# A change to a kernel

A Trainium2 kernel in raw Bass. Each change is traced through the code before it is run; then its result is given, and at the end why.

## The inputs

From the reference program:

~~~python
D_MODEL = 1024
BATCH = 1
SEQ = 1024
DEPTH = 2
HEAD_DIM = 64
ROPE_THETA = 500000.0
ROT_DIM = HEAD_DIM // 4
GRID_W = 64
EPS = 1e-6
NEG_INF = -1e30
QBLK = 128
A_HEADS = 3 * D_MODEL // (4 * HEAD_DIM)
A_WIDTH = A_HEADS * HEAD_DIM
A_PATTERNS = ((128, 1), (512, 4), (2048, 16))
B_GROUP_DIM = 64
B_GROUPS = D_MODEL // (4 * B_GROUP_DIM)
B_WIDTH = B_GROUPS * B_GROUP_DIM
B_CHUNK = 128
EVEN_IN = 3 * A_WIDTH + 2 * B_WIDTH
C_HEADS = D_MODEL // (2 * HEAD_DIM)
C_Q_RANK = D_MODEL // 4
C_KV_RANK = D_MODEL // 8
C_NOPE = HEAD_DIM
C_ROPE = HEAD_DIM // 2
C_V = HEAD_DIM
D_HEADS = D_MODEL // (2 * HEAD_DIM)
D_KV_HEADS = 2
D_GROUP = D_HEADS // D_KV_HEADS
D_THETA = 10000.0
ODD_IN = C_Q_RANK + C_KV_RANK + C_ROPE + (D_HEADS + 2 * D_KV_HEADS) * HEAD_DIM
N_EXPERTS = 16
EC_FACTOR = 2
EXPERT_FF = 512
DEPTH_2 = 1
CTX_LEN = 256
ATTN_WIDTH = D_MODEL // 2
N_Q_HEADS = ATTN_WIDTH // HEAD_DIM
N_KV_HEADS = N_Q_HEADS // 4
Q_PER_KV = N_Q_HEADS // N_KV_HEADS
WINDOW = 128
def setup_inputs(seed=0):
    out = dict(first_inputs(seed))
    for name, value in second_inputs(seed + 1).items():
        if name != "x":
            out[name + "_2"] = value
    return out
def setup_inputs(seed=0):
    import zlib
    import numpy as np
    out = dict(_drawn_inputs(seed))
    spreads = {}
    factors = {'norm_mix': 3.118,
     'even_gmlp_norm': 4.011,
     'even_b_spatial': 4.119,
     'odd_cq_norm': 8.0,
     'odd_ckv_norm': 8.0,
     'odd_dq_norm': 8.0,
     'odd_dk_norm': 8.0,
     'final_norm': 2.789,
     'ctx_2': 4.941,
     'norm1_g_2': 3.662,
     'sink_2': 8.0,
     'decay_w0_2': 3.373,
     'decay_w2_2': 3.79,
     'k_k_2': 64.0,
     'lnx_w_2': 64.0,
     'lnx_b_2': 200.0,
     'norm2_g_2': 8.0}
    for name, (base, spread) in spreads.items():
        noise = np.random.default_rng([zlib.crc32(name.encode()), seed]).standard_normal(out[name].shape)
        drawn = base * np.exp(spread * noise) if base else spread * noise
        out[name] = jnp.asarray(drawn.astype(out[name].dtype))
    for name, factor in factors.items():
        out[name] = (out[name] * factor).astype(out[name].dtype)
    return out
~~~

## The kernel

This version passes the check below. Parts that the changes do not touch are left out, as marked.

~~~python
from contextlib import ExitStack, contextmanager
import numpy as np
import concourse.bass as bass
from concourse import mybir
F32 = mybir.dt.float32
F32R = mybir.dt.float32r
U32 = mybir.dt.uint32
ALU = mybir.AluOpType
ACT = mybir.ActivationFunctionType
AX = mybir.AxisListType
P = 128
D = 1024
S = 1024
TILES = S // P
KT = D // P
# ... lines 16 to 18 left out
BANK = 512
# ... lines 20 to 22 left out
N_EXPERTS, CAP, FF = 16, 128, 512
CTX = 256
LNX_EPS = 1e-5 * 64
RW_CH = 4
T_ALL = CTX + S
CHUNK = 64
PARTS = [(0, 0), (0, 1), (1, 0)]
# ... lines 30 to 43 left out
def stage(nc, *names):
    STAGES[0] += 1
    sems = [nc.alloc_semaphore(f"{n}_s{STAGES[0]}") for n in names]
    with nc.Block(no_gpsimd_drain=True) as block:
        yield (block, *sems)
    nc.clear_and_free_semaphores(sems)
    nc.all_engine_barrier()
class Chip:
    def __init__(self, nc, dram):
        self.nc, self.dram, self.n = nc, dram, 0
        self.psum = nc.alloc_psum_tensor("psum", [P, 8, BANK], F32)
        self.dump = None
    def at(self, name, kb, shape, dt=F32):
        self.n += 1
        nbytes = int(np.prod(shape[1:])) * 4
        assert ARENA + kb * KB + nbytes <= 229344, (name, kb, shape)
        return self.nc.alloc_sbuf_tensor_at(f"{name}_{self.n}", shape, dt, offset=ARENA + int(kb * KB))
def bcast(ap, shape):
    return ap.to_broadcast(shape)
def load(c, pairs, small=False):
    with stage(c.nc, "tables_loaded") as (block, loaded):
        @block.sync
        def _(sp):
            for dst, src in pairs:
                sp.dma_start(dst, src, allow_slow_non_contiguous=small).then_inc(loaded, 16)
            sp.wait_ge(loaded, 16 * len(pairs))
def norm_rows(c, src, dst, tiles, gain, scr):
# ... lines 71 to 74 left out
    with stage(nc, "gain_loaded", "squares_summed", "roots_taken", "rows_scaled", "dve_step") as (
            block, gain_loaded, summed, roots, scaled, dve_step):
        @block.sync
        def _(sp):
            sp.dma_start(gain_b[:], gain.partition_broadcast(P)).then_inc(gain_loaded, 16)
            sp.wait_ge(gain_loaded, 16)
        @block.scalar
        def _(act):
            for t in range(tiles):
                if t >= 2:
                    act.wait_ge(summed, t - 1)
                act.activation(sq[:, t % 2], src[:, t], ACT.Square, accum_out=st[:, 0, t:t + 1]).then_inc(summed, 1)
            act.wait_ge(summed, tiles)
            act.activation(st[:, 1], st[:, 0], ACT.Sqrt, scale=1.0 / D, bias=c.eps[:, 0:1]).then_inc(roots, 1)
        @block.vector
        def _(dve):
# ... lines 91 to 94 left out
            for t in range(tiles):
                dve.scalar_tensor_tensor(dst[:, t], src[:, t], st[:, 2, t:t + 1], gain_b[:],
                                         ALU.mult, ALU.mult).then_inc(scaled, 1)
            dve.wait_ge(scaled, tiles)
def transposes(c, groups):
    nc, ps = c.nc, c.psum
    n = len(groups)
    with stage(nc, "block_transposed", "act_copied", "dve_copied") as (block, done, act_copied, dve_copied):
        @block.tensor
        def _(pe):
            for i, (srcs, dst, _, _) in enumerate(groups):
                if i >= 8:
                    pe.wait_ge(act_copied if i % 2 else dve_copied, (i - 8) // 2 + 1)
                w = dst.shape[0]
                for j, s in enumerate(srcs):
                    last = pe.transpose(ps[0:w, i % 8, j * P:(j + 1) * P], s, c.ident[:])
                last.then_inc(done, 1)
        def copy(i, eng):
            srcs, dst, scale, shift = groups[i]
# ... lines 114 to 120 left out
        def _(act):
            for i in range(1, n, 2):
                src, dst, scale, shift = copy(i, act)
                if scale is None:
                    act.activation(dst, src, ACT.Copy).then_inc(act_copied, 1)
                else:
                    act.activation(dst, src, ACT.Identity, bias=shift, scale=scale).then_inc(act_copied, 1)
        @block.vector
        def _(dve):
            for i in range(0, n, 2):
                src, dst, scale, shift = copy(i, dve)
                if scale is None:
                    dve.tensor_copy(dst, src).then_inc(dve_copied, 1)
                else:
                    dve.tensor_scalar(dst, src, scale, shift, ALU.mult, ALU.add).then_inc(dve_copied, 1)
def rows_to_cols(c, rows, cols, tiles, chunks, col0=0, scale=None, shift=None):
    groups = []
    for half in range(0, tiles, 4):
# ... lines 139 to 145 left out
def cols_in_parts(c, rows, cols, tiles, chunks, turned, scale=None, shift=None):
    ps = c.psum
    groups = [(h, k) for h in range(0, tiles, 4) for k in range(chunks)]
    with stage(c.nc, "block_transposed", "value_ready", "high_ready", "low_ready") as (block, done, value, high, low):
        @block.tensor
        def _(pe):
            for i, (h, k) in enumerate(groups):
                if i >= 8:
                    pe.wait_ge(low if scale is None else value, i - 7)
                for j in range(min(4, tiles - h)):
                    last = pe.transpose(ps[:, i % 8, j * P:(j + 1) * P], rows[:, h + j, k * P:(k + 1) * P],
                                        c.ident[:])
                last.then_inc(done, 1)
# ... lines 159 to 164 left out
        def _(act):
            for i in range(len(groups)):
                k, n, src, hi, _ = place(i)
                act.wait_ge(done, i + 1)
                if scale is not None:
                    if i >= 2:
                        act.wait_ge(low, i - 1)
                    act.activation(src, ps[:, i % 8, 0:n], ACT.Identity, bias=shift[:, k:k + 1],
                                   scale=scale[:, k:k + 1]).then_inc(value, 1)
                    act.wait_ge(value, i + 1)
                act.activation(hi, src, ACT.Copy).then_inc(high, 1)
        @block.vector
        def _(dve):
            for i in range(len(groups)):
                _, _, src, hi, lo = place(i)
                dve.wait_ge(high, i + 1)
                dve.tensor_tensor(lo, src, hi.bitcast(F32), ALU.subtract).then_inc(low, 1)
def linear(c, kt, units, weights, ring, evacuate):
    nc, ps = c.nc, c.psum
    on_act, act_evacuate, dve_evacuate = evacuate
    before = {u: sum(1 for v in range(u) if on_act(v) == on_act(u)) for u in range(len(units))}
# ... lines 186 to 188 left out
    with stage(nc, "unit_summed", "act_evacuated", "dve_evacuated", *names) as (
            block, summed, act_evac, dve_evac, *loaded):
        @block.sync
        def _(sp):
            for w, pairs in enumerate(weights):
                if w >= slots:
                    sp.wait_ge(summed, last_use[w - slots] + 1)
                dst, src = pairs(ring[w % slots])
                sp.dma_start(dst, src).then_inc(loaded[w % slots], 16)
        @block.tensor
        def _(pe):
            for u, (w, operands, shape) in enumerate(units):
                if weights:
                    pe.wait_ge(loaded[w % slots], 16 * (w // slots + 1))
# ... lines 203 to 210 left out
        def _(act):
            for u, (_, _, shape) in enumerate(units):
                if on_act(u):
                    act.wait_ge(summed, u + 1)
                    act_evacuate(u, act, ps[0:shape[0], u % 8, 0:shape[1]]).then_inc(act_evac, 1)
        @block.vector
        def _(dve):
            for u, (_, _, shape) in enumerate(units):
                if not on_act(u):
                    dve.wait_ge(summed, u + 1)
                    dve_evacuate(u, dve, ps[0:shape[0], u % 8, 0:shape[1]]).then_inc(dve_evac, 1)
# ... lines 222 to 226 left out
        weights.append(lambda slot, a=a, b=b: (slot[:, :, 0:b - a], w_rows[:, :, a:b]))
# ... lines 228 to 239 left out
def attention(c, works, scale, tiles_kb, widths, sink=None):
    nc, ps = c.nc, c.psum
    n = len(works)
    biased = works[0][3] is not None
    at = lambda name, off, shape: c.at(name, tiles_kb + off, shape)
# ... lines 245 to 248 left out
    with stage(nc, "scores_ready", "max_ready", "probs_ready", "probs_turned", "act_turned", "dve_turned",
# ... lines 250 to 256 left out
        def _(pe):
            def scores(i):
                q, pieces, _, _, _, _ = works[i]
# ... lines 260 to 265 left out
            def turn(i):
                m = len(works[i][2])
                pe.wait_ge(probs_ready, i + 1)
                if i >= 1:
                    pe.wait_ge(act_turned, i)
# ... lines 271 to 274 left out
                last.then_inc(turned, 1)
            def weigh(i):
                v = works[i][2]
                pe.wait_ge(act_turned, i + 1)
# ... lines 279 to 293 left out
        def _(act):
            def probs(i):
                w = widths(i)
                act.wait_ge(max_ready, i + 1)
                if i >= 2:
                    act.wait_ge(turned, i - 1)
# ... lines 300 to 307 left out
            for i in range(n):
                if i + 1 < n:
                    probs(i + 1)
                act.wait_ge(turned, i + 1)
# ... lines 312 to 314 left out
                act.activation(pt_b[:, i % 2, 0:m, :].rearrange("p a b -> p (a b)"), PT(0)[:, 0:m * P],
                               ACT.Copy).then_inc(act_turned, 1)
        @block.vector
        def _(dve):
# ... lines 319 to 344 left out
            for i in range(n):
# ... lines 346 to 349 left out
                dve.wait_ge(turned, i + 1)
# ... lines 351 to 359 left out
def even_mixer(c, x, w):
    nc, dram = c.nc, c.dram
# ... lines 362 to 377 left out
    with stage(nc, "dve_step") as (block, dve_step):
        @block.vector
        def _(dve):
            step = Step(dve, dve_step)
            cos = c.rope_cos[:, :, 0:8].unsqueeze(2).to_broadcast([P, TILES, 24, 8])
            sin = c.rope_sin[:, :, 0:8].unsqueeze(2).to_broadcast([P, TILES, 24, 8])
            rope(step, dve, heads[:, :, :, 0:8], heads[:, :, :, 8:16], cos, sin, [t[:] for t in tmp])
# ... lines 385 to 388 left out
    ag = c.at("mix_rows", 118, [P, TILES, D])
# ... lines 390 to 411 left out
    ps = c.psum
    with stage(nc, "mixed", "gated") as (block, mixed, gated):
        @block.tensor
        def _(pe):
            for g in range(G):
                pe.matmul(ps[:, g, :].rearrange("p (t e) -> p t e", e=64), wsT[:, g], vv[:, :, g, :],
                          start=True, stop=True).then_inc(mixed, 1)
        @block.vector
        def _(dve):
            for g in range(G):
                dve.wait_ge(mixed, g + 1)
                dve.scalar_tensor_tensor(ag[:, :, A_WIDTH + g * 64:A_WIDTH + (g + 1) * 64],
                                         ps[:, g, :].rearrange("p (t e) -> p t e", e=64), bs[:, g:g + 1],
                                         u[:, :, g * 64:(g + 1) * 64], ALU.add, ALU.mult).then_inc(gated, 1)
# ... lines 426 to 428 left out
def group_norm_rows(c, x, gain, tiles, groups, width, kb):
    sq = c.at("squares", kb, [P, tiles, groups, width])
    st = c.at("stats", kb + tiles * groups * width * 4 / KB, [P, 3, tiles, groups])
    with stage(c.nc, "sums_ready", "roots_ready", "dve_step") as (block, sums, roots, dve_step):
        @block.vector
        def _(dve):
            step = Step(dve, dve_step)
            step(dve.tensor_tensor(sq[:], x, x, ALU.mult))
            dve.tensor_reduce(st[:, 0], sq[:], AX.X, ALU.add).then_inc(sums, 1)
            dve.wait_ge(roots, 1)
            step(dve.reciprocal(st[:, 2], st[:, 1]))
            step(dve.tensor_tensor(x, x, st[:, 2].unsqueeze(3).to_broadcast([P, tiles, groups, width]), ALU.mult))
            step(dve.tensor_tensor(x, x, gain, ALU.mult))
        @block.scalar
        def _(act):
            act.wait_ge(sums, 1)
            act.activation(st[:, 1], st[:, 0], ACT.Sqrt, scale=1.0 / width, bias=c.eps[:, 0:1]).then_inc(roots, 1)
# ... lines 446 to 452 left out
def experts(c, x, layer):
    nc, dram, ps = c.nc, c.dram, c.psum
    hn = c.at("h_rows", 38, [P, TILES, D])
    hT = c.at("h_cols", 70, [P, KT, S])
    norm_rows(c, x, hn, TILES, dram["norm_ffn"][layer], 102)
# ... lines 458 to 465 left out
    gates = c.at("gates", 4.5, [P, N_EXPERTS])
    tokens = c.at("tokens", 4.625, [P, N_EXPERTS], U32)
    h_dram, x_dram = dram["h_scratch"], dram["x_scratch"]
    with stage(nc, "stored", "router_loaded", "logits_ready", "max_off", "exp_ready", "aff_ready", "turned",
               "best_ready", "best_turned", "dve_step") as (
            block, stored, router_loaded, logits_ready, max_off, exp_ready, aff_ready, turned, best_ready,
            best_turned, dve_step):
        @block.sync
        def _(sp):
            sp.dma_start(wr[:], dram["moe_w_router"][layer].rearrange("(k p) e -> p k e", p=P))\
              .then_inc(router_loaded, 16)
            sp.dma_start(h_dram.rearrange("(t p) d -> p t d", p=P), hn[:]).then_inc(stored, 16)
            sp.dma_start(x_dram.rearrange("(t p) d -> p t d", p=P), x[:]).then_inc(stored, 16)
            sp.wait_ge(stored, 32)
        @block.tensor
        def _(pe):
# ... lines 482 to 488 left out
            for t in range(TILES):
                last = pe.transpose(ps[0:16, 1 + t // 4, (t % 4) * P:(t % 4 + 1) * P], lg[:, t], c.ident[:])
            last.then_inc(turned, 1)
            pe.wait_ge(best_ready, 1)
            pe.transpose(ps[:, 3, 0:16], best[:], c.ident[0:16, 0:16])
            pe.transpose(ps[:, 3, 16:32], bestf[:], c.ident[0:16, 0:16]).then_inc(best_turned, 1)
        @block.scalar
        def _(act):
            act.wait_ge(max_off, 1)
            act.activation(lg[:], lg[:], ACT.Exp).then_inc(exp_ready, 1)
        @block.vector
        def _(dve):
            step = Step(dve, dve_step)
            flat = ps[:, 0, 0:128].rearrange("p (t e) -> p t e", e=16)
            wide = lambda a: a.unsqueeze(2).to_broadcast([P, TILES, 16])
            dve.wait_ge(logits_ready, 1)
            step(dve.tensor_reduce(sm[:, 0], flat, AX.X, ALU.max))
            dve.tensor_tensor(lg[:], flat, wide(sm[:, 0]), ALU.subtract).then_inc(max_off, 1)
            dve.wait_ge(exp_ready, 1)
            step(dve.tensor_reduce(sm[:, 0], lg[:], AX.X, ALU.add))
            step(dve.reciprocal(sm[:, 1], sm[:, 0]))
            dve.tensor_tensor(lg[:], lg[:], wide(sm[:, 1]), ALU.mult).then_inc(aff_ready, 1)
            dve.wait_ge(turned, 1)
            step(dve.tensor_copy(aff[:], ps[0:16, 1:3, :].rearrange("p a b -> p (a b)")))
            for r in range(CAP // 8):
                b = best[:, r * 8:(r + 1) * 8]
                step(dve.max(b, aff[:]))
                step(dve.max_index(besti[:, r * 8:(r + 1) * 8], b, aff[:]))
                step(dve.match_replace(aff[:], b, aff[:], -1.0))
            dve.tensor_copy(bestf[:], besti[:]).then_inc(best_ready, 1)
            dve.wait_ge(best_turned, 1)
            step(dve.tensor_copy(gates[:], ps[:, 3, 0:16]), dve.tensor_copy(tokens[:], ps[:, 3, 16:32]))
# ... lines 521 to 552 stand in the diff
                if e >= 2:
                    pool.wait_ge(turned, e - 1)
# ... lines 555 to 565 stand in the diff
                                        compute_op=ALU.add).then_inc(scattered, 16)
            pool.wait_ge(scattered, 16 * NE)
        @block.tensor
        def _(pe):
# ... lines 570 to 648 stand in the diff
    hn = c.at("h_rows", 134, [P, TILES, D])
    hT = c.at("h_cols", 38, [P, KT, S])
    norm_rows(c, x, hn, TILES, dram["norm_mix"][1], 180)
    rows_to_cols(c, hn, hT, TILES, KT)
    low = c.at("latent_rows", 118, [P, TILES, 416])
    dqk = c.at("d_rows", 131, [P, TILES, 768])
    dv = c.at("dv_rows", 155, [P, TILES, 128])
    spans = [(0, 416), (416, 928), (928, 1184)]
    def copy_out(s, t, act, p):
        if s == 0:
            return act.activation(low[:, t], p, ACT.Copy)
        if s == 1:
            return act.activation(dqk[:, t, 0:512], p, ACT.Copy)
        act.activation(dqk[:, t, 512:640], p[:, 0:128], ACT.Copy)
        return act.activation(dv[:, t], p[:, 128:256], ACT.Copy)
    linear_rows(c, hT, KT, dram["odd_w_in"][0], spans, 70, 3, TILES, lambda s: True, copy_out, None)
    gains = c.at("norm_gains", 38, [P, 512])
    load(c, [(gains[:, 0:256], dram["odd_cq_norm"][0].partition_broadcast(P)),
             (gains[:, 256:384], dram["odd_ckv_norm"][0].partition_broadcast(P)),
             (gains[:, 384:448], dram["odd_dq_norm"][0].partition_broadcast(P)),
             (gains[:, 448:512], dram["odd_dk_norm"][0].partition_broadcast(P))])
    wide = lambda a, g, w: a.unsqueeze(1).unsqueeze(1).to_broadcast([P, TILES, g, w])
    group_norm_rows(c, low[:, :, 0:256].unsqueeze(2), wide(gains[:, 0:256], 1, 256), TILES, 1, 256, 40)
    group_norm_rows(c, low[:, :, 256:384].unsqueeze(2), wide(gains[:, 256:384], 1, 128), TILES, 1, 128, 40)
# ... lines 673 to 677 left out
    with stage(c.nc, "dve_step") as (block, dve_step):
        @block.vector
        def _(dve):
# ... lines 681 to 684 left out
            kr = low[:, :, 384:416].unsqueeze(2)
# ... lines 686 to 689 left out
    mix = c.at("mix_rows", 175, [P, TILES, D])
# ... lines 691 to 702 left out
    rows_to_cols(c, low, lowT, TILES, 3)
# ... lines 704 to 707 left out
    linear(c, 2, [(0, lambda slot, k, t=t, h=h: (lowT[:, k, t * P:(t + 1) * P], wq[:, k, h * 384:(h + 1) * 384]), (P, 384))
                  for h in range(2) for t in range(TILES)], [], [None],
           (lambda u: True,
            lambda u, act, p: act.activation(q[:, u % 8, (u // 8) * 384:(u // 8 + 1) * 384], p, ACT.Copy), None))
    qr = q[:].rearrange("p t (h e) -> p t h e", e=96)
    tmp = [c.at("rope_tmp", 84 + 4 * i, [P, TILES, 8, 16]) for i in range(4)]
    with stage(c.nc, "dve_step") as (block, dve_step):
        @block.vector
        def _(dve):
            step = Step(dve, dve_step)
            rope(step, dve, qr[:, :, :, 64:80], qr[:, :, :, 80:96], table(c.rope_cos, 8, 24, 8),
                 table(c.rope_sin, 8, 24, 8), [t[:] for t in tmp])
# ... lines 720 to 726 left out
    def split_kv(u, dve, p):
# ... lines 728 to 730 left out
        dve.tensor_copy(kcr[:, t, 4 * h:4 * h + 4, 64:96], low[:, t, 384:416].unsqueeze(1).to_broadcast([P, 4, 32]))
        return dve.tensor_copy(vcr[:, t, 4 * h:4 * h + 4, :], p4[:, :, 64:128])
    linear(c, 1, [(0, lambda slot, k, t=t, h=h: (lowT[:, 2, t * P:(t + 1) * P], wkv[:, h * 512:(h + 1) * 512]), (P, 512))
# ... lines 734 to 744 left out
def second_block(c, x):
    nc, dram, ps = c.nc, c.dram, c.psum
# ... lines 747 to 756 left out
    with stage(nc, "cleared", "loaded", "turned", "copied") as (block, cleared, loaded, turned, copied):
        @block.gpsimd
        def _(pool):
            pool.memset(va[:], 0.0).then_inc(cleared, 1)
            pool.memset(vb[:], 0.0).then_inc(cleared, 1)
        @block.sync
        def _(sp):
            sp.wait_ge(cleared, 2)
            for r, src in rows:
                sp.dma_start(va[r:r + src.shape[0], :], src).then_inc(loaded, 16)
            for tap in range(3):
                cw = dram["conv_w_2"][0, tap]
                sp.dma_start(vb[14 * tap:14 * tap + 12, :], flat(cw[0:1536])).then_inc(loaded, 16)
                sp.dma_start(vb[14 * tap + 12:14 * tap + 13, 0:64], cw[1536:1600].unsqueeze(0)).then_inc(loaded, 16)
                sp.dma_start(vb[14 * tap + 13:14 * tap + 14, 0:96], cw[1600:1696].unsqueeze(0)).then_inc(loaded, 16)
        @block.tensor
        def _(pe):
            pe.wait_ge(loaded, 16 * (len(rows) + 9))
            pe.transpose(ps[:, 0, 0:P], va[:], c.ident[:])
            pe.transpose(ps[:, 1, 0:P], vb[:], c.ident[:]).then_inc(turned, 1)
        @block.vector
        def _(dve):
            dve.wait_ge(turned, 1)
            dve.tensor_copy(conv[:], ps[:, 1, 0:42])
            dve.tensor_copy(vT[:, 0:48], ps[:, 0, 0:48])
            dve.tensor_copy(vT[:, 64:92], ps[:, 0, 64:92]).then_inc(copied, 1)
            dve.wait_ge(copied, 1)
        @block.scalar
        def _(act):
            act.wait_ge(copied, 1)
            act.activation(vT[:, 48:64], ps[:, 0, 48:64], ACT.Silu).then_inc(copied, 1)
            act.wait_ge(copied, 2)
    cond = vT[:, 48:64].rearrange("p (a k) -> p k a", k=KT)
    w_ada = dram["w_ada_2"][0].rearrange("(k p) n -> p k n", p=P)
    ring = [c.at("weights", 38 + 16 * i, [P, KT, BANK]) for i in range(4)]
    linear(c, KT, [(u // 4, lambda slot, k, u=u: (slot[:, k, (u % 4) * P:(u % 4 + 1) * P], cond[:, k]), (P, 2))
                   for u in range(48)],
           [lambda slot, w=w: (slot[:], w_ada[:, :, w * BANK:(w + 1) * BANK]) for w in range(12)], ring,
# ... lines 795 to 800 left out
        def _(dve):
            step = Step(dve, dve_step)
            step(dve.tensor_scalar(mods[:, 0], mod3[:, 1, :, 0], 1.0, None, ALU.add),
                 dve.tensor_scalar(mods[:, 1], mod3[:, 1, :, 1], 1.0, None, ALU.add),
                 dve.tensor_scalar(mods[:, 2], mod3[:, 4, :, 0], 1.0, None, ALU.add))
# ... lines 806 to 838 left out
        def _(sp):
            sp.dma_start(dram["h_scratch"].rearrange("(k p) s -> p k s", p=P), hT[:]).then_inc(stored, 16)
            sp.dma_start(dram["x_scratch"].rearrange("(t p) d -> p t d", p=P), x[:]).then_inc(stored, 16)
            sp.wait_ge(stored, 32)
        @block.vector
        def _(dve):
            step = Step(dve, dve_step)
            rope(step, dve, heads[:, :, 0:10, 0:32], heads[:, :, 0:10, 32:64], table(c.rope_cos),
                 table(c.rope_sin), [t[:] for t in tmp])
            step(dve.tensor_copy(qk[:, :, 640:704], qk[:, :, 576:640]),
                 dve.tensor_copy(qk[:, :, 704:768], qk[:, :, 512:576]))
# ... lines 850 to 858 left out
        def _(dve):
            Step(dve, dve_step)(dve.tensor_scalar(sinks[:, 0], sinks[:, 1], float(HD) ** 0.5, None, ALU.mult))
    works = []
    for h in range(8):
        r, kv = slice(64 * (h % 2), 64 * (h % 2) + 64), h // 4
        kc = 4 if h % 2 == kv else 5
        for t in range(TILES):
            a, b = max(t - 1, 0), min(t + 2, TILES)
            n = (b - a) * P
            first = min(n, 256)
            pieces = [(0, qkT[r, kc, 0:CTX]), (CTX, qkT[r, kc, CTX + a * P:CTX + a * P + first])]
# ... lines 870 to 886 left out
    W = 256
# ... lines 888 to 891 left out
    sg = c.at("gates", 150, [P, 2, 2, W])
# ... lines 893 to 897 left out
    with stage(nc, "weights_loaded_0", "weights_loaded_1", "products_ready", "sigmoids_ready", "branches_gated",
               "merged") as (block, l0, l1, products, sigmoids, gated, merged):
        loaded = (l0, l1)
        @block.sync
        def _(sp):
            for n in range(NW):
# ... lines 904 to 906 left out
                for dst, src in ((wgt[:, n % 2, 0], gates_a), (wgt[:, n % 2, 1], gates_r),
                                 (wbr[:, n % 2, 0], wa), (wbr[:, n % 2, 1], wr)):
                    sp.dma_start(dst, src[:, :, cols]).then_inc(loaded[n % 2], 16)
        @block.tensor
        def _(pe):
            for i in range(NW * TILES):
                n, t = divmod(i, TILES)
                pe.wait_ge(loaded[n % 2], 64 * (n // 2 + 1))
# ... lines 915 to 928 left out
        def _(act):
            for i in range(NW * TILES):
                act.wait_ge(products, i + 1)
                if i >= 2:
                    act.wait_ge(gated, i - 1)
                for j in range(2):
                    act.activation(sg[:, i % 2, j], ps[:, 4 * (i % 2) + j, 0:W], ACT.Sigmoid).then_inc(sigmoids, 1)
# ... lines 936 to 955 left out
            def _(dve):
                dve.tensor_copy(spread[:, j], mod3[:, i, :, 0].unsqueeze(2).to_broadcast([P, KT, P]))\
                   .then_inc(spread_out, 1)
                dve.wait_ge(spread_out, 1)
# ... lines 960 to 979 left out
        def _(dve):
            dve.tensor_copy(g2k[:], g2[:]).then_inc(moved, 1)
            dve.wait_ge(moved, 1)
# ... lines 983 to 989 left out
def mlp(c, x, h, up_raw, down_raw, up, down, hidden, act_tmp, gated, gate):
    nc, dram, ps = c.nc, c.dram, c.psum
    steps = 4 * D // 256
    w_up = dram["w_mlp_up_2"][0].rearrange("(k p) n -> p k n", p=P)
    w_down = dram["w_mlp_down_2"][0].rearrange("(s k p) n -> s p k n", p=P, k=2)
    with stage(nc, "up_loaded_0", "up_loaded_1", "down_loaded_0", "down_loaded_1", "up_high", "up_split",
# ... lines 996 to 1001 left out
        def _(sp):
            for s in range(steps):
                if s >= 2:
                    sp.wait_ge(up_split, s - 1)
                sp.dma_start(up_raw[:, s % 2], w_up[:, :, s * 256:(s + 1) * 256]).then_inc(up_loaded[s % 2], 16)
                if s >= 2:
                    sp.wait_ge(down_split, s - 1)
                sp.dma_start(down_raw[:, s % 2], w_down[s]).then_inc(down_loaded[s % 2], 16)
        @block.tensor
        def _(pe):
            def do_up(s):
                pe.wait_ge(up_split, s + 1)
                for i in range(4):
                    half, f = i // 2, i % 2
# ... lines 1016 to 1023 left out
            def do_down(s):
                pe.wait_ge(down_split, s + 1)
                for i in range(16):
                    u = 16 * s + i
                    t, half = i // 2, i % 2
# ... lines 1029 to 1037 left out
                    last.then_inc(down_done, 1)
# ... lines 1039 to 1044 left out
        def _(act):
            def up_hi(s):
# ... lines 1047 to 1049 left out
                act.activation(up[:, 0], up_raw[:, s % 2], ACT.Copy).then_inc(up_high, 1)
            def down_hi(s):
                act.wait_ge(down_loaded[s % 2], 16 * (s // 2 + 1))
                if s >= 1:
                    act.wait_ge(down_done, 16 * s)
                act.activation(down[:, 0], down_raw[:, s % 2], ACT.Copy).then_inc(down_high, 1)
            def square(s, half):
                for i in (2 * half, 2 * half + 1):
# ... lines 1058 to 1065 left out
                    if s >= 1:
                        act.wait_ge(down_done, 16 * (s - 1) + 8 * (half + 1))
                    act.activation(hidden[:, 0, i % 2, half * 512:(half + 1) * 512], act_tmp[:, 1, i % 2],
                                   ACT.Copy).then_inc(hidden_high, 1)
# ... lines 1070 to 1082 left out
        def _(dve):
# ... lines 1084 to 1098 left out
            def add(s, tiles):
                for i in range(2 * tiles[0], 2 * tiles[-1] + 2):
                    u = 16 * s + i
                    t, cols = i // 2, slice((i % 2) * 512, (i % 2 + 1) * 512)
                    dve.wait_ge(down_done, u + 1)
# ... lines 1104 to 1129 left out
def rwkv(c, hT, hcT, w_in, conv, vT):
    nc, dram, ps = c.nc, c.dram, c.psum
# ... lines 1132 to 1140 left out
    with stage(nc, "weights_loaded_0", "weights_loaded_1", "edges_cleared", "summed", "copied", "convolved",
               "dve_step") as (block, l0, l1, edges, summed, copied, convolved, dve_step):
        loaded = (l0, l1)
        @block.sync
        def _(sp):
            for w, (a, b) in enumerate(cuts):
                if w >= 2:
                    sp.wait_ge(summed, 3 * 4 * (w - 1))
                sp.dma_start(ring[w % 2][:, :, 0:b - a], rw_w[:, :, a:b]).then_inc(loaded[w % 2], 16)
        @block.gpsimd
        def _(pool):
            for col in (0, CTX + 1, T_ALL + 2):
                pool.memset(ub[:, :, col:col + 1], 0.0).then_inc(edges, 1)
        @block.tensor
        def _(pe):
            for j in range(14):
                w = j // 4
                pe.wait_ge(loaded[w % 2], 16 * (w // 2 + 1))
                o = starts[j] - 768 - 512 * w
                for i, (a, b, _) in enumerate(parts):
                    u = 3 * j + i
                    if u >= 6:
                        pe.wait_ge(copied, u - 5)
# ... lines 1164 to 1169 left out
        def _(act):
            for j in range(14):
                if j >= 2:
                    act.wait_ge(convolved, j - 1)
                for i, (a, b, o) in enumerate(parts):
                    u = 3 * j + i
                    act.wait_ge(summed, u + 1)
                    act.activation(ub[0:widths[j], j % 2, o:o + b - a], ps[0:widths[j], u % 6, 0:b - a], ACT.Copy)\
                       .then_inc(copied, 1)
        @block.vector
        def _(dve):
            step = Step(dve, dve_step)
            dve.wait_ge(edges, 3)
            for j in range(14):
                dve.wait_ge(copied, 3 * j + 3)
# ... lines 1185 to 1208 left out
    with stage(nc, "squared", "summed", "rooted", "dve_step", "normalised") as (
            block, squared, summed, rooted, dve_step, normalised):
        pieces = [(j, a, min(a + 512, T_ALL)) for j in range(4) for a in range(0, T_ALL, 512)]
# ... lines 1212 to 1223 left out
        def _(pe):
            pe.wait_ge(squared, 1)
            for i, (j, a, b) in enumerate(pieces):
                if i >= 8:
                    pe.wait_ge(normalised, i - 7)
                pe.matmul(ps[:, i % 8, 0:b - a], blocks[:], sq[:, j, a:b], start=True, stop=True).then_inc(summed, 1)
        @block.scalar
        def _(act):
            act.wait_ge(normalised, len(pieces))
            act.activation(sq[:], sq[:], ACT.Sqrt).then_inc(rooted, 1)
# ... lines 1234 to 1239 left out
    half = c.at("half_biases", 36.625, [P, 16])
# ... lines 1241 to 1251 left out
        (b.lw, b.F, b.e1, b.e2, b.e3, b.rate, b.kd, b.bt, b.kt, b.bb, b.kb, b.rk) = (
            c.at(name, 6 + 14 * g + n, [P, 2, P]) for n, name in enumerate((
                "log_decay", "running_log", "exp_after", "exp_before", "exp_inverse", "rate", "key", "b_scaled",
                "k_scaled", "b_to_end", "k_to_end", "r_times_key")))
# ... lines 1256 to 1274 left out
        def _(act):
            act.activation(rw[0:32, 12, :], rw[0:32, 12, :], ACT.Tanh).then_inc(tanh_done, 1)
            act.wait_ge(tanh_done, 1)
# ... lines 1278 to 1307 left out
        def _(act):
            act.activation(hg, hg, ACT.Sigmoid).then_inc(gate_open, 1)
            act.wait_ge(variance, 1)
            act.activation(st[:, 1], st[:, 0], ACT.Sqrt, scale=1.0 / 64, bias=lneps[:, 0:1]).then_inc(root, 1)
        @block.tensor
        def _(pe):
            pe.wait_ge(gate_open, 1)
            for t in range(TILES):
                pe.matmul(ps[:, t, :], rw[0:96, 13, CTX + t * P:CTX + (t + 1) * P], g2[:], start=True, stop=True)\
                  .then_inc(gates_ready, 1)
# ... lines 1318 to 1340 left out
    for _ in range(lag):
# ... lines 1342 to 1346 left out
def scan(c, d, tiles, m):
    nc, ps = c.nc, c.psum
    (rw, vrow, y, sc, ka, half, rks, mk, keep, m1, m1T, w2, lm, eye, kk, r_, k_, DEC) = (m[n] for n in (
        "rw vrow y sc ka half rks mk keep m1 m1T w2 lm eye kk r_ k_ DEC").split())
# ... lines 1351 to 1358 left out
    slot = lambda par, jj: 2 * par + jj
# ... lines 1360 to 1603 left out
                    dve.tensor_tensor(b.kt[:], b.kd[:], b.e3[:], ALU.mult).then_inc(s["scaled"], 1)
# ... lines 1605 to 1687 left out
    before, after = np.where(k >= q, 0, NEG), np.where(k <= q, 0, NEG)
# ... lines 1689 to 1708 left out
def constants():
# ... lines 1710 to 1712 left out
    half = np.arange(P) // 64
# ... lines 1714 to 1718 left out
def build(nc, dram, out, dump=None, last=None, only=None):
# ... lines 1720 to 1723 left out
    c.ident = c.at("identity", 0, [P, P])
# ... lines 1725 to 1730 left out
        def _(pool):
            pool.memset(c.eps[:], EPS).then_inc(eps_set, 1)
            pool.wait_ge(eps_set, 1)
# ... lines 1734 to 1752 left out
        def _(sp):
            sp.dma_start(out[0].rearrange("(t p) d -> p t d", p=P), rows[:]).then_inc(result_stored, 16)
            sp.wait_ge(result_stored, 16)
# ... lines 1756 to 1759 left out
    arrays, dram = {}, {}
# ... lines 1761 to 1763 left out
        dram[name] = nc.dram_tensor("in_" + name, a.shape, F32, kind="ExternalInput").ap()
    for name in ("h_scratch", "x_scratch"):
        dram[name] = nc.dram_tensor(name, (S, D), F32).ap()
# ... lines 1767 to 1769 left out
~~~

## The check

Each version is built for the chip and then run in the instruction-level simulator with its race detector on. The run must end, and the outputs must be finite and agree with the reference within bounds. A version can fail by a data race, a semaphore race, a deadlock, NaN or inf, wrong values, a read of memory that it has not written, or a refusal by the build. The simulator fills memory that was never written with NaN and refuses most reads of bytes that still belong to an earlier tile.

## Change 1, to the kernel above

~~~diff
--- before.py
+++ after.py
@@ -521,32 +521,43 @@
     if c.dump:
         c.dump("gates", gates)
     NE = N_EXPERTS
-    wg = c.at("w_gate", 38, [P, 2, KT, FF])
-    wu = c.at("w_up", 70, [P, 2, KT, FF])
-    wd = c.at("w_down", 102, [P, 2, 4, D])
-    xs = c.at("picked", 134, [P, 2, D])
-    xT = c.at("picked_cols", 142, [P, 2, KT, P])
-    sg = c.at("silu_gate", 150, [P, 2, FF])
-    ac = c.at("activated", 154, [P, 2, FF])
-    aT = c.at("activated_cols", 158, [P, 2, 4, P])
-    y = c.at("expert_out", 162, [P, 2, D])
-    with stage(nc, "gate_up_loaded_0", "gate_up_loaded_1", "down_loaded_0", "down_loaded_1", "picked_0", "picked_1",
-               "picked_turned", "picked_copied", "gate_up_done", "silu_done", "activated", "act_turned",
-               "act_copied", "down_done", "scaled_dve", "scattered", "scaled_act") as (
-            block, gu0, gu1, dn0, dn1, pk0, pk1, turned, copied, gate_up, silu, activated, aturned, acopied, down,
-            scaled, scattered, scaled_act):
-        gu, dn, pk = (gu0, gu1), (dn0, dn1), (pk0, pk1)
+    RAW_SLOTS, PART_SLOTS = 6, 5
+    raw = c.at("weights_raw", 38, [P, RAW_SLOTS, 4, BANK])
+    part = c.at("weight_parts", 38 + 8 * RAW_SLOTS, [P, PART_SLOTS, 2, 4, BANK], F32R)
+    kb = 38 + 8 * RAW_SLOTS + 16 * PART_SLOTS
+    xs = c.at("picked", kb, [P, 2, D])
+    xT = c.at("picked_parts", kb + 8, [P, 2, KT, P], F32R)
+    sg = c.at("silu_gate", kb + 16, [P, FF])
+    ac = c.at("activated", kb + 18, [P, FF])
+    aT = c.at("activated_parts", kb + 20, [P, 2, 4, P], F32R)
+    y = c.at("expert_out", kb + 24, [P, 2, D])
+    pieces = []
+    for e in range(NE + 1):
+        if e < NE:
+            pieces += [("gate", e, 0), ("gate", e, 1), ("up", e, 0), ("up", e, 1)]
+        if e >= 1:
+            pieces += [("down", e - 1, 0), ("down", e - 1, 1)]
+    at_piece = {q: n for n, q in enumerate(pieces)}
+    AHEAD = PART_SLOTS - 1
+    def source(kind, e, h):
+        if kind == "down":
+            return dram["moe_w_down"][layer, e].rearrange("(h k p) n -> h p k n", p=P, k=2)[h]
+        return dram["moe_w_" + kind][layer, e].rearrange("(h k p) f -> h p k f", p=P, k=4)[h]
+    with stage(nc, "picked_0", "picked_1", "picked_turned", "picked_high", "picked_low", "high_ready", "low_ready",
+               "piece_used", "silu_done", "activated", "act_turned", "act_high", "act_low", "scaled", "scattered",
+               *[f"piece_loaded_{i}" for i in range(RAW_SLOTS)]) as (
+            block, pk0, pk1, turned, picked_high, picked_low, high, low, used, silu, activated, aturned, act_high,
+            act_low, scaled, scattered, *loaded):
+        pk = (pk0, pk1)
         @block.sync
         def _(sp):
-            for e in range(NE):
-                b = e % 2
-                if e >= 2:
-                    sp.wait_ge(gate_up, e - 1)
-                sp.dma_start(wg[:, b], dram["moe_w_gate"][layer, e].rearrange("(k p) f -> p k f", p=P)).then_inc(gu[b], 16)
-                sp.dma_start(wu[:, b], dram["moe_w_up"][layer, e].rearrange("(k p) f -> p k f", p=P)).then_inc(gu[b], 16)
-                if e >= 2:
-                    sp.wait_ge(down, e - 1)
-                sp.dma_start(wd[:, b], dram["moe_w_down"][layer, e].rearrange("(k p) f -> p k f", p=P)).then_inc(dn[b], 16)
+            for n, q in enumerate(pieces):
+                if n >= RAW_SLOTS:
+                    sp.wait_ge(low, n - RAW_SLOTS + 1)
+                slot = raw[:, n % RAW_SLOTS]
+                if q[0] == "down":
+                    slot = slot.rearrange("p (k g) f -> p k (g f)", g=2)
+                sp.dma_start(slot, source(*q)).then_inc(loaded[n % RAW_SLOTS], 16)
         @block.gpsimd
         def _(pool):
             def pick(e):
@@ -555,11 +566,11 @@
                 pool.indirect_dma_start(xs[:, e % 2], None, h_dram,
                                         bass.IndirectOffsetOnAxis(tokens[:, e:e + 1], 0)).then_inc(pk[e % 2], 16)
             pick(0)
+            pick(1)
             for e in range(NE):
-                if e + 1 < NE:
-                    pick(e + 1)
-                pool.wait_ge(scaled, e + 1)
-                pool.wait_ge(scaled_act, e + 1)
+                if e + 2 < NE:
+                    pick(e + 2)
+                pool.wait_ge(scaled, 2 * e + 2)
                 if e >= 1:
                     pool.wait_ge(scattered, 16 * e)
                 pool.indirect_dma_start(x_dram, bass.IndirectOffsetOnAxis(tokens[:, e:e + 1], 0), y[:, e % 2], None,
@@ -570,79 +581,114 @@
             def turn(e):
                 pe.wait_ge(pk[e % 2], 16 * (e // 2 + 1))
                 if e >= 1:
-                    pe.wait_ge(copied, 2 * e)
+                    pe.wait_ge(picked_low, 2 * e)
                 for k in range(KT):
                     last = pe.transpose(ps[:, k // 4, (k % 4) * P:(k % 4 + 1) * P], xs[:, e % 2, k * P:(k + 1) * P],
                                         c.ident[:])
                 last.then_inc(turned, 1)
             turn(0)
-            for e in range(NE):
-                b = e % 2
-                pe.wait_ge(copied, 2 * e + 2)
-                pe.wait_ge(gu[b], 32 * (e // 2 + 1))
-                if e >= 1:
-                    pe.wait_ge(activated, e)
-                for bank, wt in ((2, wg), (3, wu)):
-                    for k in range(KT):
-                        last = pe.matmul(ps[:, bank, :], xT[:, b, k], wt[:, b, k], start=(k == 0), stop=(k == KT - 1))
-                last.then_inc(gate_up, 1)
-                if e + 1 < NE:
+            for n, (kind, e, h) in enumerate(pieces):
+                w = part[:, n % PART_SLOTS]
+                if h == 0 and kind == "gate":
+                    pe.wait_ge(picked_low, 2 * e + 2)
+                    if e >= 1:
+                        pe.wait_ge(activated, e)
+                if h == 0 and kind == "down":
+                    pe.wait_ge(act_low, e + 1)
+                    if e >= 1:
+                        pe.wait_ge(scaled, 2 * e)
+                pe.wait_ge(low, n + 1)
+                for m, (a, b) in enumerate(PARTS):
+                    first, final = h == 0 and m == 0, h == 1 and m == 2
+                    if kind == "down":
+                        for half in range(2):
+                            for k in range(2):
+                                last = pe.matmul(ps[:, 5 + half, :], aT[:, a, 2 * h + k], w[:, b, 2 * k + half],
+                                                 start=(first and k == 0), stop=(final and k == 1))
+                    else:
+                        for k in range(4):
+                            last = pe.matmul(ps[:, 2 if kind == "gate" else 3, :], xT[:, a, 4 * h + k], w[:, b, k],
+                                             start=(first and k == 0), stop=(final and k == 3))
+                last.then_inc(used, 1)
+                if (kind, h) == ("up", 1) and e + 1 < NE:
                     turn(e + 1)
-                pe.wait_ge(activated, e + 1)
-                if e >= 1:
-                    pe.wait_ge(acopied, e)
-                for k in range(4):
-                    last = pe.transpose(ps[:, 4, k * P:(k + 1) * P], ac[:, b, k * P:(k + 1) * P], c.ident[:])
-                last.then_inc(aturned, 1)
-                pe.wait_ge(acopied, e + 1)
-                pe.wait_ge(dn[b], 16 * (e // 2 + 1))
-                if e >= 1:
-                    pe.wait_ge(scaled, e)
-                    pe.wait_ge(scaled_act, e)
-                for half in range(2):
+                e_act = 0 if (kind, e, h) == ("up", 0, 1) else e + 1 if (kind, h) == ("down", 1) and e + 1 < NE else None
+                if e_act is not None:
+                    pe.wait_ge(activated, e_act + 1)
+                    if e_act >= 1:
+                        pe.wait_ge(act_low, e_act)
                     for k in range(4):
-                        last = pe.matmul(ps[:, 5 + half, :], aT[:, b, k], wd[:, b, k, half * 512:(half + 1) * 512],
-                                         start=(k == 0), stop=(k == 3))
-                last.then_inc(down, 1)
+                        last = pe.transpose(ps[:, 4, k * P:(k + 1) * P], ac[:, k * P:(k + 1) * P], c.ident[:])
+                    last.then_inc(aturned, 1)
+        def behind(n, gate_up_done, down_done):
+            if 0 <= n - AHEAD < len(pieces):
+                kind, e, h = pieces[n - AHEAD]
+                if (kind, h) == ("up", 1):
+                    gate_up_done(e)
+                    if e == 0:
+                        down_done(-1)
+                if (kind, h) == ("down", 1):
+                    down_done(e)
         @block.scalar
         def _(act):
-            for e in range(NE):
-                b = e % 2
-                act.wait_ge(gate_up, e + 1)
-                if e >= 2:
-                    act.wait_ge(activated, e - 1)
-                act.activation(sg[:, b], ps[:, 2, :], ACT.Silu).then_inc(silu, 1)
-                act.wait_ge(down, e + 1)
-                if e >= 2:
-                    act.wait_ge(scattered, 16 * (e - 1))
-                act.activation(y[:, b, 512:1024], ps[:, 6, :], ACT.Copy, scale=gates[:, e:e + 1])\
-                   .then_inc(scaled_act, 1)
-        @block.vector
-        def _(dve):
-            def copy_rows(e):
-                dve.wait_ge(turned, e + 1)
-                if e >= 2:
-                    dve.wait_ge(gate_up, e - 1)
+            def gate_up_done(e):
+                act.wait_ge(used, at_piece["up", e, 1] + 1)
+                if e >= 1:
+                    act.wait_ge(activated, e)
+                act.activation(sg[:], ps[:, 2, :], ACT.Silu).then_inc(silu, 1)
+                if e + 1 < NE:
+                    picked_hi(e + 1)
+            def picked_hi(e):
+                act.wait_ge(turned, e + 1)
                 for h in range(2):
-                    dve.tensor_copy(xT[:, e % 2, 4 * h:4 * h + 4].rearrange("p a b -> p (a b)"), ps[:, h, :])\
-                       .then_inc(copied, 1)
-            copy_rows(0)
-            for e in range(NE):
-                b = e % 2
+                    act.activation(xT[:, 0, 4 * h:4 * h + 4].rearrange("p a b -> p (a b)"), ps[:, h, :], ACT.Copy)\
+                       .then_inc(picked_high, 1)
+            def down_done(e):
+                if e + 1 < NE:
+                    act.wait_ge(aturned, e + 2)
+                    act.activation(aT[:, 0].rearrange("p a b -> p (a b)"), ps[:, 4, :], ACT.Copy)\
+                       .then_inc(act_high, 1)
+                if e >= 0:
+                    act.wait_ge(used, at_piece["down", e, 1] + 1)
+                    if e >= 2:
+                        act.wait_ge(scattered, 16 * (e - 1))
+                    for half in range(2):
+                        act.activation(y[:, e % 2, half * 512:(half + 1) * 512], ps[:, 5 + half, :], ACT.Copy,
+                                       scale=gates[:, e:e + 1]).then_inc(scaled, 1)
+            picked_hi(0)
+            for n in range(len(pieces) + AHEAD):
+                if n < len(pieces):
+                    act.wait_ge(loaded[n % RAW_SLOTS], 16 * (n // RAW_SLOTS + 1))
+                    if n >= PART_SLOTS:
+                        act.wait_ge(used, n - PART_SLOTS + 1)
+                    act.activation(part[:, n % PART_SLOTS, 0], raw[:, n % RAW_SLOTS], ACT.Copy).then_inc(high, 1)
+                behind(n, gate_up_done, down_done)
+        @block.vector
+        def _(dve):
+            def gate_up_done(e):
                 dve.wait_ge(silu, e + 1)
-                if e >= 2:
-                    dve.wait_ge(aturned, e - 1)
-                dve.tensor_tensor(ac[:, b], sg[:, b], ps[:, 3, :], ALU.mult).then_inc(activated, 1)
+                if e >= 1:
+                    dve.wait_ge(aturned, e)
+                dve.tensor_tensor(ac[:], sg[:], ps[:, 3, :], ALU.mult).then_inc(activated, 1)
                 if e + 1 < NE:
-                    copy_rows(e + 1)
-                dve.wait_ge(aturned, e + 1)
-                if e >= 2:
-                    dve.wait_ge(down, e - 1)
-                dve.tensor_copy(aT[:, b].rearrange("p a b -> p (a b)"), ps[:, 4, :]).then_inc(acopied, 1)
-                dve.wait_ge(down, e + 1)
-                if e >= 2:
-                    dve.wait_ge(scattered, 16 * (e - 1))
-                dve.tensor_scalar(y[:, b, 0:512], ps[:, 5, :], gates[:, e:e + 1], None, ALU.mult).then_inc(scaled, 1)
+                    picked_lo(e + 1)
+            def picked_lo(e):
+                for h in range(2):
+                    dve.wait_ge(picked_high, 2 * e + h + 1)
+                    lo, hi = (xT[:, i, 4 * h:4 * h + 4].rearrange("p a b -> p (a b)") for i in (1, 0))
+                    dve.tensor_tensor(lo, ps[:, h, :], hi.bitcast(F32), ALU.subtract).then_inc(picked_low, 1)
+            def down_done(e):
+                if e + 1 < NE:
+                    dve.wait_ge(act_high, e + 2)
+                    lo, hi = (aT[:, i].rearrange("p a b -> p (a b)") for i in (1, 0))
+                    dve.tensor_tensor(lo, ps[:, 4, :], hi.bitcast(F32), ALU.subtract).then_inc(act_low, 1)
+            picked_lo(0)
+            for n in range(len(pieces) + AHEAD):
+                if n < len(pieces):
+                    dve.wait_ge(high, n + 1)
+                    dve.tensor_tensor(part[:, n % PART_SLOTS, 1], raw[:, n % RAW_SLOTS],
+                                      part[:, n % PART_SLOTS, 0].bitcast(F32), ALU.subtract).then_inc(low, 1)
+                behind(n, gate_up_done, down_done)
     load(c, [(x[:], x_dram.rearrange("(t p) d -> p t d", p=P))])
 def odd_mixer(c, x):
     dram = c.dram
~~~

### Trace

1. The diff, hunk by hunk.
 - Buffers: `wg`, `wu`, `wd` go; `raw` (6 slots), `part` (5 slots, F32R), single-buffered `xT`, `aT` with two parts each, single `sg`, `ac`, and double `xs`, `y` come.
 - `pieces`, `at_piece`, `AHEAD` = 4, `source`, and a new semaphore list.
 - sync: one load per piece, `loaded[n % 6]`, throttled by `low`.
 - gpsimd: `pick(1)` up front, `pick(e + 2)` in the loop, one wait `scaled >= 2e+2`.
 - tensor: piece loop with three products, banks 2, 3, 5, 6; transposes in banks 0, 1, 4.
 - scalar: high parts, Silu, both halves of `y`. vector: low parts and the gate product.

2. Layout. `raw` is 6·4·512·4 = 48 KiB, from 38 to 86; `part` is 5·2·4·512·4 = 80 KiB, to 166. `xs` ends at 174, `xT` at 182, `sg` at 184, `ac` at 186, `aT` at 190, `y` at 198. The passing code places `mix_rows` at 175 with 32 KiB, ending at 207 under the same assert, so 198 fits. `gates` and `tokens` sit near 4.5 and are not overlaid. `hn` and `hT` are overlaid, but `hn` is read back through `h_dram`, whose store was awaited by `sp.wait_ge(stored, 32)` in the earlier stage.

3. Piece order. Expert 0 gives n = 0..3. Expert e ≥ 1 starts at 4+6(e-1): gate, gate, up, up, then down(e-1) twice. So down(0) is 8, 9; up(1,1) is 7; up(2,1) is 13; down(1) is 14, 15; down(15) is 94, 95. The total is 96.

4. Do weight rows match activation chunks? Gate and up split 1024 = 2·4·128, and the operand is `xT[:, a, 4 * h + k]` against `w[:, b, k]`: matched. Down splits 512 = 2·2·128; the slot is viewed `p (k g) f -> p k (g f)`, so index 2k+half holds row chunk k, columns half·512 onward. `w[:, b, 2 * k + half]` with `aT[:, a, 2 * h + k]` is correct. `PARTS` gives hi·hi, hi·lo and lo·hi, since `a` picks the activation part and `b` the weight part.

5. Accumulation flags. Gate: `start` only at h=0, m=0, k=0, `stop` at h=1, m=2, k=3. Down has one start per half, in banks 5 and 6 separately. The Trainium skill's PSUM page says a first matmul clears bits across its bank; each group has its own bank, and the transposes use 0, 1 and 4, so no open group is cleared.

6. Raw ring. SP at n=6 waits `low >= 1`: piece 0's subtraction has read raw[0], and it waited `high >= 1`, so ACT's read is also over. At n=95 the wait is 90, meaning piece 89, same slot 5. Each `loaded` semaphore has one DMA in flight: load n+6 follows `low` n+1, which follows ACT's wait on load n. Values are 16·(n//6+1), correct.

7. Part ring. ACT at n=5 waits `used >= 1`, so piece 0's matmuls are done before slot 0 is rewritten. DVE writes part 1 only after `high >= n + 1`, inheriting that order. PE waits `low >= n + 1`, which covers both parts.

8. Deadlock at the start? PE: `turn(0)` needs pick(0); ACT `picked_hi(0)`, then DVE `picked_lo(0)` brings `picked_low` to 2. ACT converts 0..7, the last needing used ≥ 3. At n=7, `pieces[3]` is up(0,1): ACT waits used ≥ 4, gives `silu` 1, then `picked_hi(1)` waits turned ≥ 2. PE runs `turn(1)` directly after piece 3, before its wait on `activated`. DVE raises `activated` to 1 before `picked_lo(1)`. PE transposes `ac`, `aturned` 1; `down_done(-1)` then makes `aT` and `act_low` 1. Nothing circles.

9. Middle trip. n=11, `pieces[7]`: ACT needs used ≥ 8, available because gate(1,0) needs `activated` 1 and `picked_low` 4. ACT then waits turned ≥ 3, from `turn(2)` after piece 7. DVE gives `activated` 2. PE runs 8 and 9 (needing `act_low` 1, `low` 10), then transposes for e_act=1 with `activated` 2. n=13, `pieces[9]`: ACT waits aturned ≥ 2, then used ≥ 10; `scaled` becomes 2. Piece 14 needs `act_low` 2 and `scaled` 2, both from n=13, whose conversion needed only used ≥ 9. The lag of four leaves PE enough ready pieces.

10. Could the later pool order block `turn`? pick(4) comes after scatter(1), which needs `scaled >= 4`, raised at n=19. `turn(4)` follows piece 19 and ACT awaits it only at n=23. pick(3) follows scatter(0), needing `scaled` 2 from n=13, and `turn(3)` is awaited at n=17. No cycle.

11. Last trips. up(15,1) is piece 91, handled at n=95. `down_done(14)` at n=97 waits aturned ≥ 16, issued after piece 93 with e_act = 15. `down_done(15)` at n=99 waits used ≥ 96 and scattered ≥ 224. The loop runs to 99, so it is reached, and pool waits scattered ≥ 256.

12. Does single `xT` get overwritten under a matmul? `picked_hi(e + 1)` waits turned ≥ e+2, incremented by a transpose behind up(e,1)'s matmuls. The TensorE page states matmuls start and complete in program order, so those reads are over. DVE's low half follows `picked_high`. For `aT`, `aturned` e+2 comes from transposes issued after down(e,1), which closes it the same way.

13. `sg` is rewritten after `activated >= e`, `ac` after `aturned >= e`. `xs` slot for pick(e) waits turned ≥ e-1, so turn(e-2) has finished. `y[e % 2]` waits scattered ≥ 16(e-1), so scatter e-2 has landed; pool waits each scatter before issuing the next, so that count is unambiguous.

14. Bank conflicts. Banks 0 and 1: DVE reads bank h only after ACT's copy of bank h, while ACT may be in the other; PE returns after `picked_low >= 2 * e`. Bank 4: ACT, then DVE via `act_high`, then PE via `act_low`. Bank 2 or 3 is rewritten after `activated >= e`, which follows Silu. Up(e) rides on gate's wait in PE order. Banks 5, 6: ACT only, then `scaled >= 2 * e`.

15. Legality. Both operands of each product are F32R, written by ACT or DVE as such, and the subtraction reads `hi.bitcast(F32)`, as `cols_in_parts` does. Transposes keep fp32 `xs`, `ac` and `c.ident`. DVE has at most one PSUM input. Matmul outputs are 512 columns, one bank. No DMA casts: `raw` is F32. The three products lose only lo·lo, so accuracy stays near fp32.

16. Weighing. No fault was met. The riskiest access is ACT's rewrite of single-buffered `xT` for the next expert, closed by `act.wait_ge(turned, e + 1)` with the transpose queued behind the last up matmul. The next riskiest is the four-piece lag against five part slots, closed by the counts in steps 8 to 11. The forecast is that this version passes.

Verdict before the run: it passes the check (chance of passing: 88 in 100).

### Result

The version passed the check.

## Why change 1 passed

A near version deadlocked:

~~~text
DeadlockException: Deadlock detected!
simulate(): machine quiescent with 16 timeline(s) still parked — deadlock:
  Core 0: ACT waits for PE, PE waits for PL, PL waits for ACT.
  Core 0: ACT is stuck at I-8634 (Activation, kernel.
~~~

From that version to this one:

~~~diff
--- before.py
+++ after.py
@@ -567,7 +567,8 @@
                                         bass.IndirectOffsetOnAxis(tokens[:, e:e + 1], 0)).then_inc(pk[e % 2], 16)
             pick(0)
+            pick(1)
             for e in range(NE):
-                if e + 1 < NE:
-                    pick(e + 1)
+                if e + 2 < NE:
+                    pick(e + 2)
                 pool.wait_ge(scaled, 2 * e + 2)
                 if e >= 1:
~~~

The weak place is the Pool queue's order between picks and scatters. ACT now lags the pieces by `AHEAD` = 4 and waits for the next expert's transposes before it scales the previous expert. At n=11, `gate_up_done(1)` runs `picked_hi(2)`, which waits `turned` ≥ 3. That needs `turn(2)`, hence `pick(2)`. ACT raises `scaled` to 2 only at n=13, in `down_done(0)`.

Here `pick(1)` stands before the loop, so trip e=0 issues `pick(2)` ahead of `pool.wait_ge(scaled, 2 * e + 2)`, and its own `turned` ≥ 1 is already met by `turn(0)`. Later, `pick(3)` sits behind `scaled` ≥ 2 (n=13) and is needed at n=17; `pick(4)` sits behind `scaled` ≥ 4 (n=19) and is needed at n=23.

In the near version trip e=0 issued only `pick(1)`, so `pick(2)` stood behind `scaled` ≥ 2. That gives the message's circle: ACT waits for PE (`turned`), PE for PL (`pk0` at 32), PL for ACT (`scaled`). The message names no semaphores, so n=11 is the likely point.

The rule comes from the code: a wait on the in-order Pool queue also holds every pick behind it. The old kernel was safe with a one-expert lead because its PE queue put expert 0's down product before `turn(2)`, and ACT and DVE each scaled their half of expert 0's rows before waiting on anything that needs `turn(2)`.

On a chip. No chip run of this version is shown, and a pass in the simulator leaves that open.

The trace in hindsight. The forecast was right. Step 10 decided it: it set the picks against the `scaled` waits and found that `pick(3)` and `pick(4)` arrive in time, which recounts correctly. It started one trip late, though. `pick(2)`, needed at n=11 and the one that hung the near version, was never traced; step 9 took `turn(2)` "after piece 7" without asking when its rows are fetched. Step 16 then ranked the rewrite of `xT` as riskiest and did not mention the pick lead.

The run settles in the simulator the doubts about deadlock and accuracy in steps 8 to 11 and 15. None of the steps rested on left-out lines.

To carry over. When a change makes an engine run some pieces behind and fetches share an in-order queue with scatters, trace the first fetch that stands behind the scatter's wait. Check that its data is not needed, through other engines, before the instruction that meets that wait.
